# A change to a kernel

A Trainium2 kernel in raw Bass. Each change is traced through the code before it is run; then its result is given, and at the end why.

## The inputs

From the reference program:

~~~python
D_MODEL = 1024
BATCH = 1
SEQ = 1024
DEPTH = 1
D_SSM = D_MODEL // 2
SSM_GROUP = 16
N_SSM_GROUPS = D_SSM // SSM_GROUP
SSM_STATE = 64
HEAD_DIM = 64
D_ATTN = D_MODEL - D_SSM
N_HEADS = D_ATTN // HEAD_DIM
N_KV_HEADS = 2
GQA = N_HEADS // N_KV_HEADS
D_KV = N_KV_HEADS * HEAD_DIM
D_IN = D_SSM + D_ATTN + 6 * D_KV + 3 * N_HEADS
CMP_BLOCK = 32
CMP_STRIDE = 16
SEL_BLOCK = 64
SEL_TOPK = 16
N_LOCAL_BLOCKS = 2
WINDOW = 512
Q_BLOCK = 128
N_BUCKETS = 32
MAX_DISTANCE = 128
N_GROUPS = 4
EXPERTS_PER_GROUP = 8
TOPK_EXPERT = 2
D_EXPERT = D_MODEL // 4
EPS = 1e-6
NEG = -1e30
BIG = 1e9
kernel_name = 'hymba_s5_nsa_hier_moe_block'
~~~

## The kernel

This version passes the check below. Parts that the changes do not touch are left out, as marked.

~~~python
from contextlib import ExitStack
import numpy as np
import concourse.bass as bass
from concourse import mybir
F32 = mybir.dt.float32
I32 = mybir.dt.int32
ALU = mybir.AluOpType
ACT = mybir.ActivationFunctionType
AX = mybir.AxisListType
P = 128
T = 1024
D = 1024
NT = T // P
KD = D // P
EPS = 1e-6
MASKED = -1e30
GROUPS, GH, STATE, STEPS = 32, 16, 64, 8
GL = GROUPS // 2
CHUNKS = T // STEPS
HEADS, KV, HD = 8, 2, 64
GQA = HEADS // KV
# ... lines 22 to 27 left out
NG, EPG, E, DE = 4, 8, 32, 256
UN, WBUFS = 4, 5
FIXED = (0, 1, 2, 16, 17, 18)
RANKED, FULL = E // 2 - 3, 7
# ... lines 32 to 35 left out
DUMMY = T
# ... lines 37 to 41 left out
def bucket_of(dist):
    half = BUCKETS // 2
    n = np.maximum(dist, 0)
    nf = np.maximum(n, 1).astype(np.float32)
# ... lines 46 to 57 left out
def constants():
# ... lines 59 to 64 left out
    mats = {
# ... lines 66 to 69 left out
        "ones": np.ones((P, P)),
        "row": np.broadcast_to(q, (P, P)),
        "first8": np.broadcast_to(EPG - np.arange(EPG), (P, EPG)),
        "over": np.broadcast_to(P * np.arange(1, 9), (P, 8)),
        "token": 1.0 * (q[:, None] + P * np.arange(NT)[None, :]),
# ... lines 75 to 81 stand in the diff
    at, cols = {}, 0
    for name, a in mats.items():
        at[name] = (cols, a.shape[1])
        cols += a.shape[1]
    return np.concatenate([a for a in mats.values()], 1).astype(np.float32), at, tables
class Chain:
    def __init__(self, eng, sem, n=0):
        self.eng, self.sem, self.n = eng, sem, n
# ... lines 90 to 93 left out
    def note(self, ins):
        self.n += 1
        ins.then_inc(self.sem, 1)
    def sync(self):
        self.eng.wait_ge(self.sem, self.n)
def bc(ap, n, at):
    dims = [list(d) for d in ap.ap]
    dims.insert(at, [0, n])
    return bass.AP(tensor=ap.tensor, offset=ap.offset, ap=dims)
def stage_project(nc, d, m, psum, sem, sb):
# ... lines 104 to 113 left out
    rstd = sb("rstd", [P, NT])
# ... lines 115 to 132 left out
    x_in = m["tiles_in"]
# ... lines 134 to 141 left out
    exp_in, exp_out = m["exp_in"], m["exp_out"]
    chain_s = m["chain_s"]
    w_dmas = [4, 1, 5, 2]
    loads = [(512, 512), (1024, 512), (1536, 280), (0, 512)]
# ... lines 146 to 152 left out
    with nc.Block() as block:
# ... lines 154 to 253 left out
        def _(pe):
# ... lines 255 to 268 left out
                nc.tensor.matmul(psum[3], m["ones"], diag.rearrange("p i q -> p (i q)"), start=True, stop=True
                                 ).then_inc(scale_done, 1)
# ... lines 271 to 296 left out
            def job(k):
                kind, load, n, half, dst = jobs[k]
# ... lines 299 to 308 left out
                for c in range(KD):
# ... lines 310 to 313 left out
                    elif load == 3:
                        tok = ht[:, c, :].rearrange("p (c j) -> p j c", j=STEPS)[:, n]
# ... lines 316 to 394 left out
    V = nc.vector
# ... lines 396 to 404 left out
    V = nc.vector
    def tt(o, a, b, op):
        chain(V.tensor_tensor(o, a, b, op))
    def ts(o, a, s1, s2, o1, o2=None):
        if o2 is None:
            chain(V.tensor_scalar(o, a, s1, None, o1))
        else:
            chain(V.tensor_scalar(o, a, s1, s2, o1, o2))
# ... lines 413 to 537 left out
    for _ in range(3):
# ... lines 539 to 552 left out
    V = nc.vector
# ... lines 554 to 564 left out
    both = 2 * GH
# ... lines 566 to 580 left out
    chain_s = m["chain_s"]
# ... lines 582 to 587 left out
        dst = (ut[:, 4 * n:4 * n + 4] if n < 8 else
               m1[:, (n - 8) // 4, 4 * ((n - 8) % 4):4 * ((n - 8) % 4) + 4])
# ... lines 590 to 734 left out
            def tt(o, a, b, op):
                chain(V.tensor_tensor(o, a, b, op))
# ... lines 737 to 789 left out
    V = nc.vector
    rows_d = m["bias_rows"]
    flat = m["prob"].rearrange("p u n -> p (u n)")
# ... lines 793 to 799 left out
    hid = sb("hid", [HD, 2, P])
# ... lines 801 to 804 left out
    pos_in, zeroed = sem("cmp_pos_in"), sem("cmp_zeroed")
# ... lines 806 to 814 left out
    chain_s, act_s = m["chain_s"], sem("cmp_act_chain")
# ... lines 816 to 970 left out
def stage_attend(nc, d, m, psum, sem, sb):
    V = nc.vector
# ... lines 973 to 981 left out
    o_out, o_ready = m["o_out"], m["o_ready"]
    chain_s = m["chain_s"]
# ... lines 984 to 989 left out
    parts = [[(v, j) for v in range(KV) for j in range(len(brs))] for _, _, brs in units]
    passes = [0]
    for ps in parts:
        passes.append(passes[-1] + len(ps))
    def cols(u, v, j):
        return v * T + j * 512
    def pieces(u):
        c, _, brs = units[u]
# ... lines 998 to 1011 left out
    with nc.Block() as block:
# ... lines 1013 to 1050 left out
        def _(act):
            def exps(u, v):
                c, i, brs = units[u]
                for j, br in enumerate(brs):
                    n, at, h = len(blocks(c, br)) * P, cols(u, v, j), v * GQA + i
# ... lines 1056 to 1070 left out
        def _(pe):
# ... lines 1072 to 1105 left out
            def outputs(u):
# ... lines 1107 to 1113 left out
                where = {(v, j, n): at for at, (v, j, _, n, _) in enumerate(here)}
                for j, br in enumerate(brs):
                    vals = m["vs"] if br == 0 else m["vw"]
                    b = blocks(c, br)
                    for n, kb in enumerate(b):
                        for v in range(KV):
                            half, at = slice(v * HD, v * HD + HD), where[v, j, n]
# ... lines 1121 to 1133 left out
        def _(dve):
# ... lines 1135 to 1137 left out
            def biased(u):
# ... lines 1139 to 1142 left out
                if len(brs) == 2:
                    n = (c + 1) * P
                    for v in range(KV):
                        dve.wait_ge(qk_done, 2 * u + v + 1)
                        for j in range(2):
                            at = cols(u, v, j)
# ... lines 1149 to 1152 left out
                for v in range(KV):
                    dve.wait_ge(qk_done, 2 * u + v + 1)
                    at, bias = cols(u, v, 0), m["near"][:, v * GQA + i]
# ... lines 1156 to 1159 left out
                    else:
                        lowest(out[:, at:at + n], got, bias, 3.0e38, low[:, u % 2, v, 0:1]).then_inc(low_done, 1)
            def coefficients(u):
                c, i, brs = units[u]
                for br in brs:
                    dve.wait_ge(e_done, passes[u + 1])
# ... lines 1166 to 1187 left out
    return bass.AP(tensor=zeros.tensor, offset=zeros.offset, ap=[list(zeros.ap[0]), [last.offset - zeros.offset, 2], [1, n]])
def mix(nc, dve, m, psum, c, br):
    if c:
        dve.wait_ge(m["o_ready"] if br else m["o_half"], c)
    nc.vector.tensor_tensor(m["mix_tmp"][:, br], psum[6 + br], m["mix_bt"][:, br], ALU.mult).then_inc(m["o_out"], 1)
def add_branches(nc, gp, m, c):
    tile = (slice(None), slice(None), slice(c * P, c * P + P))
    for br in range(2):
        gp.wait_ge(m["o_out"], 2 * c + br + 1)
        if br:
            gp.wait_ge(m["o_half"], c + 1)
# ... lines 1199 to 1231 stand in the diff
                    load_down(nc, d, m, sp, loads[i][0][1], buffer_of(i))
                elif i < 6:
                    load_gate_up(nc, d, m, sp, loads[i - 4][0][1], buffer_of(i - 4))
# ... lines 1235 to 1238 left out
            sp.wait_ge(o_done, 2 * NT)
            for j in (2, 3):
                load_gate_up(nc, d, m, sp, loads[j][0][1], buffer_of(j))
            sp.wait_ge(t_out, 12)
            sp.wait_ge(m["x_stored"][1], 16 * 2)
# ... lines 1244 to 1255 stand in the diff
                n = 2 * i + half
                if n >= 4:
                    pe.wait_ge(x_done, n - 3)
                for k in range(KD):
# ... lines 1260 to 1262 left out
                ins.then_inc(o_done, 1)
# ... lines 1264 to 1273 left out
            def route(i):
                pe.wait_ge(t_out, 2 * i + 2)
                if i >= 2:
                    pe.wait_ge(l_out, i - 1)
                for k in range(KD):
# ... lines 1279 to 1284 stand in the diff
            project(0, 1)
            for i in range(NT):
                if i + 2 == NT:
                    pe.wait_ge(m["o_ready"], NT)
# ... lines 1289 to 1302 stand in the diff
                dst = m["x1"][:, i, half * 512:half * 512 + 512]
# ... lines 1304 to 1312 stand in the diff
                                       ALU.mult, ALU.add).then_inc(l_out, 1)
            def transposed(i):
                if i >= 2:
                    dve.wait_ge(l_done, i - 1)
                for half in range(2):
# ... lines 1318 to 1339 stand in the diff
    statics = [(c, [("fixed", e)], {e // half}) for c, e in enumerate(FIXED)]
    statics = [statics[k] for k in (0, 3, 1, 4, 2, 5)]
    singles = [(len(FIXED) + 2 * r + h, [("ranked", h, r)], {h}) for r in range(FULL) for h in range(2)]
    pairs = [(len(FIXED) + FULL + r, [("ranked", h, r) for h in range(2)], {0, 1}) for r in range(FULL, RANKED)]
    order = statics + [(singles if kind == "S" else pairs).pop(0) for kind in "SSPSSPSSPSSPSSPSSPSS"]
    assert not singles and not pairs and len(order) == COLS
    passes, loads = [], []
    for col, experts, halves in order:
        passes.append((col, list(range(len(loads), len(loads) + len(experts))), halves))
        loads += [(what, len(passes) - 1) for what in experts]
    return passes, loads
# ... lines 1351 to 1359 left out
def stage_moe(nc, d, m, psum, sem, sb, out):
    V = nc.vector
    passes, loads = plan()
    NP = len(passes)
# ... lines 1364 to 1385 stand in the diff
    rank = sb("rank", [P, 2, RANKED])
    paired = sb("paired", [P, 2, RANKED])
    place = sb("place", [P, 2, RANKED])
    col = sb("col", [P, E])
    cap = sb("cap", [P, E])
    adj = sb("adj", [P, E])
# ... lines 1392 to 1394 left out
    ovbase = sb("ovbase", [P, E])
    cm = sb("cm", [P, 2 * NT, 8])
# ... lines 1397 to 1415 stand in the diff
    rstd = sb("rstd3", [P, NT])
    newton = sb("newton3", [P, 4])
    last_in = [(t, 48) for t in m["tiles_in"]] + [(sem(f"x_last{n}"), 16) for n in range(NT // 2)]
    ss_done, root_done, o_done, out_stored = sem("ss3_done"), sem("root3_done"), sem("o_done3"), sem("out_stored")
    last_rows = m["x_rows"].rearrange("(i p) n -> i p n", p=P)
    out_rows = out[0].rearrange("(i p) n -> i p n", p=P)
    limits = []
    nth = [sum(buffer_of(i) == buffer_of(j) for i in range(j + 1)) for j in range(len(loads))]
    gathered = [sum(i % UN == n % UN for i in range(n + 1)) for n in range(NP)]
    over_w = 1 + max(nth[j] for j in range(len(loads)) if buffer_of(j) == 0)
# ... lines 1426 to 1434 stand in the diff
        gp.wait_ge(s["y_dve"], n + 1)
        if n and halves & passes[n - 1][2]:
            gp.wait_ge(stored[(n - 1) % 2], 16 * ((n - 1) // 2 + 1))
        nc.gpsimd.indirect_dma_start(m["x_rows"], bass.IndirectOffsetOnAxis(m["tok"][:, at:at + 1], 0), y[:, n % 2], None,
                                     bounds_check=limits[0], oob_is_err=False, compute_op=ALU.add).then_inc(stored[n % 2], 16)
    def pe_x(pe, n, b, wait):
        for part in range(2):
            if wait:
                pe.wait_ge(s["x_out"], 2 * n - 1 + part)
# ... lines 1444 to 1456 left out
    def pe_hid(pe, n, p):
        pe.wait_ge(s["hid"], n + 1)
# ... lines 1459 to 1462 left out
    def pe_down(pe, n, bufs, p, wait):
        pe.wait_ge(s["h_out"], n + 1)
# ... lines 1465 to 1468 left out
        for part in range(2):
# ... lines 1470 to 1475 left out
    def act_gate(act, n, p):
        act.wait_ge(s["gu"], n + 1)
        nc.scalar.activation(act_g[:, p], psum[2 + p][:, 0:DE], ACT.Silu).then_inc(s["act"], 1)
# ... lines 1479 to 1481 left out
    def act_y(act, n, p, before):
        act.wait_ge(s["y_done"], n + 1)
        if before is not None:
            act.wait_ge(stored[p], before)
        nc.scalar.copy(y[:, p, 0:512], psum[6]).then_inc(s["y_act"], 1)
    def dve_x(dve, n, p):
        for part in range(2):
            dve.wait_ge(s["x_t"], 2 * n + 1 + part)
            V.tensor_tensor(xt[:, p, 4 * part:4 * part + 4], psum[part].rearrange("p (k q) -> p k q", k=4),
                            bc(m["g2"][:, 4 * part:4 * part + 4], P, 2), ALU.mult).then_inc(s["x_out"], 1)
    def dve_hid(dve, n, at, p):
        dve.wait_ge(s["act"], n + 1)
        V.scalar_tensor_tensor(hid[:, p], act_g[:, p], m["slot_coef"][:, bass.ds(at, 1)], psum[2 + p][:, DE:2 * DE],
                               ALU.mult, ALU.mult).then_inc(s["hid"], 1)
    def dve_y(dve, n, p, before):
        dve.wait_ge(s["y_done"], n + 1)
        if before is not None:
            dve.wait_ge(stored[p], before)
# ... lines 1500 to 1510 left out
    with nc.Block() as block:
        @block.sync
        def _(sp):
            for j in range(WBUFS, len(loads)):
                what, n = loads[j]
                if j == len(FIXED):
                    sp.wait_ge(ids_ready, 1)
                if what[0] == "fixed":
                    e = what[1]
                else:
                    at = what[1] * RANKED + what[2]
                    e = sp.value_load(m["ids"][0:1, at:at + 1], min_val=0, max_val=E - 1)
                sp.wait_ge(s["gu"], loads[j - WBUFS][1] + 1)
                load_gate_up(nc, d, m, sp, e, buffer_of(j))
# ... lines 1525 to 1531 stand in the diff
                sp.wait_ge(s["y_done"], NP + k)
                load_gate_up(nc, d, m, sp, e, 0)
# ... lines 1534 to 1536 left out
            sp.wait_ge(stored[1], 16 * (NP // 2))
            sp.wait_ge(stored[0], 16 * extra + 16 * over_st)
            for i in range(NT):
                sp.dma_start(m["x1"][:, i], last_rows[i]).then_inc(last_in[i][0], 16)
            for i in range(NT):
                sp.wait_ge(o_done, i + 1)
                sp.dma_start(out_rows[i], m["x1"][:, i]).then_inc(out_stored, 16)
# ... lines 1544 to 1558 stand in the diff
            for n in range(NP):
                if UN <= n + 2 < NP:
                    if n + 2 == len(FIXED):
                        gp.wait_ge(lists_ready, 1)
                    gp.wait_ge(s["x_t"], 2 * (n + 2 - UN) + 2)
# ... lines 1564 to 1567 left out
            def over(k):
                for p in range(2):
                    gp.wait_ge(stored[p], 16 * (NP // 2))
                nc.gpsimd.tensor_copy(tok_o[:], m["tok"][:, bass.ds(k + COLS, 1)]).then_inc(s["tok"], 1)
                gp.wait_ge(s["tok"], k + 1)
                gp.sem_inc(s["let_go"], 1)
                nc.gpsimd.indirect_dma_start(xg[:, 0], None, m["xn_rows"], bass.IndirectOffsetOnAxis(tok_o[:], 0),
                                             bounds_check=limits[0], oob_is_err=False).then_inc(x_in[0], 16)
                gp.wait_ge(s["y_act"], k + NP + 1)
                gp.wait_ge(s["y_dve"], k + NP + 1)
                gp.sem_inc(s["let_go"], 1)
                nc.gpsimd.indirect_dma_start(m["x_rows"], bass.IndirectOffsetOnAxis(tok_o[:], 0), y[:, 0], None,
                                             bounds_check=limits[0], oob_is_err=False, compute_op=ALU.add).then_inc(stored[0], 16)
                gp.wait_ge(stored[0], 16 * k + 16 * over_st + 16)
# ... lines 1582 to 1590 stand in the diff
                    act_y(act, n - 1, (n - 1) % 2, rows_out(n - 1))
                act_hid(act, n, n % 2)
# ... lines 1593 to 1599 left out
            for q in range(NT // 2):
                for i in (2 * q, 2 * q + 1):
                    act.wait_ge(*last_in[i])
                    nc.scalar.activation(y[:, i % 2], m["x1"][:, i], ACT.Square, accum_out=ss[:, i:i + 1]).then_inc(ss_done, 1)
                act.wait_ge(ss_done, 2 * q + 2)
                nc.scalar.activation(root[:, 2 * q:2 * q + 2], ss[:, 2 * q:2 * q + 2], ACT.Sqrt, bias=m["eps"], scale=1.0 / D
# ... lines 1606 to 1625 stand in the diff
                for j in passes[n][1]:
                    pe.wait_ge(w_in[buffer_of(j)], 32 * nth[j])
                pe_gu(pe, n, bufs, n % 2)
                if n + 1 < NP:
                    pe.wait_ge(x_in[(n + 1) % UN], 16 * gathered[n + 1])
                    pe_x(pe, n + 1, (n + 1) % UN, True)
                if n:
                    for j in passes[n - 1][1]:
                        pe.wait_ge(wd_in[buffer_of(j)], 16 * nth[j])
# ... lines 1635 to 1642 stand in the diff
            def over_tile(k):
                pe.wait_ge(x_in[0], 16 * k + 16 * over_x)
# ... lines 1645 to 1652 left out
        def _(dve):
            chain = Chain(dve, chain_s, m["chained"])
            def tt(o, a, b, op):
                chain(V.tensor_tensor(o, a, b, op))
            def ts(o, a, v, op, v2=None, op2=None):
                chain(V.tensor_scalar(o, a, v, v2, op) if op2 is None else V.tensor_scalar(o, a, v, v2, op, op2))
            def stt(o, a, v, b, op, op2):
# ... lines 1660 to 1708 stand in the diff
                    V.tensor_tensor(row_hot[:, n:n + 4], bc(c[name][:, n:n + 4], P, 2), bc(m["row"], 4, 1), ALU.is_equal
                                    ).then_inc(hot_ready, 1)
            def take_list(c0, c1):
                w = c1 - c0
# ... lines 1713 to 1724 stand in the diff
                stt(key[:], cnt[:], float(E), m["tie"], ALU.mult, ALU.add)
                tt(wins[:], bc(by_half(key), RANKED, 2), bc(by_half(key), RANKED, 3), ALU.is_gt)
                reduce(rank[:], wins[:], ALU.add)
# ... lines 1728 to 1733 left out
                dve.sem_inc(ids_ready, 1)
# ... lines 1735 to 1754 left out
                chain(V.tensor_tensor_scan(ovend[:], m["ones"][:, 0:E], nov[:], 0.0, ALU.mult, ALU.add))
# ... lines 1756 to 1777 left out
                hot = tile_hot[:, :, 1]
# ... lines 1779 to 1781 left out
                tt(tile_hot[:, :, 0], hot, bc(c["val"], w, 2), ALU.mult)
                yield
                for k in range(2):
                    part = slice(k * NT, k * NT + NT)
# ... lines 1786 to 1795 left out
            parts = rest()
# ... lines 1797 to 1801 left out
            for n in range(NP):
# ... lines 1803 to 1806 left out
                    dve_y(dve, n - 1, (n - 1) % 2, rows_out(n - 1))
# ... lines 1808 to 1814 stand in the diff
                    some(5)
# ... lines 1816 to 1821 left out
            for q in range(NT // 2):
                pair = slice(2 * q, 2 * q + 2)
                dve.wait_ge(root_done, q + 1)
# ... lines 1825 to 1831 stand in the diff
        psum = [banks[:, i * 512:(i + 1) * 512] for i in range(8)]
        def sem(name):
            return ctx.enter_context(nc.semaphore(name))
        def allocator(stack):
            return lambda name, shape, dt=F32: stack.enter_context(nc.sbuf_tensor(name, shape, dt))
        def stage(fn, *args):
            with ExitStack() as own:
                fn(nc, d, m, psum, sem, allocator(own), *args)
        keep = allocator(ctx)
        consts, at, _ = constants()
# ... lines 1842 to 1851 left out
        m["tok"] = keep("tok", [P, COLS + SLOT_TILES_EXTRA], I32)[:]
        m["bias_rows"] = nc.dram_tensor("bias_rows", (HEADS, BIAS_COLS), F32, kind="Internal").ap()
        m["xn_rows"] = nc.dram_tensor("xn_rows", (T, D), F32, kind="Internal").ap()
        m["x_rows"] = nc.dram_tensor("x_rows", (T, D), F32, kind="Internal").ap()
# ... lines 1856 to 1861 stand in the diff
        m["w_in"], m["wd_in"] = [sem(f"e_w{n}") for n in range(WBUFS)], [sem(f"e_wd{n}") for n in range(WBUFS)]
        with ExitStack() as most:
            shared = allocator(most)("shared", [P, 24 * 1024])
            used = 0
            def part(pattern, width, **sizes):
# ... lines 1867 to 1897 left out
            with ExitStack() as attn:
# ... lines 1899 to 1913 left out
                m["mix_bt"] = keep("mix_bt", [P, 2, 512])
                m["o_out"], m["o_half"], m["o_ready"] = sem("o_out"), sem("o_half"), sem("o_ready")
                with ExitStack() as scored:
                    bias = allocator(scored)("bias", [P, 512 + HEADS * BIAS_W])
# ... lines 1918 to 1927 stand in the diff
def kernel(**inputs):
# ... lines 1929 to 1931 left out
    consts, _, tables = constants()
# ... lines 1933 to 1940 left out
~~~

## The check

Each version is built for the chip and then run in the instruction-level simulator with its race detector on. The run must end, and the outputs must be finite and agree with the reference within bounds. A version can fail by a data race, a semaphore race, a deadlock, NaN or inf, wrong values, a read of memory that it has not written, or a refusal by the build. The simulator fills memory that was never written with NaN and refuses most reads of bytes that still belong to an earlier tile. The race detector takes semaphore waits and drains, with what follows from them, as order. Queue order serves between TensorE's matmuls and transposes, except in the row-tile case below; on another engine it does not order a compute instruction's write after an earlier compute instruction's read, whatever the distance. It also counts as data races, when nothing orders them, two engines on one PSUM bank and 32-partition quadrant, reads included; two matmuls from different row tiles of one tiling mode into one bank and quadrant; and two Pool instructions in which different Q7 cores both read or both write the same 16 partitions, the cores being counted from each operand's start partition. A wait on an engine's compute instruction covers its earlier compute instructions. Most reads of SBUF or PSUM bytes last written under another tensor's name are refused, padding included.

## Change 1, to the kernel above

~~~diff
--- before.py
+++ after.py
@@ -75,7 +75,6 @@
         "tie": np.broadcast_to(E - 1.0 - np.arange(E), (P, E)),
         "first": np.broadcast_to(np.repeat([len(FIXED), len(FIXED) + 1], RANKED), (P, 2 * RANKED)),
         "back": np.broadcast_to(np.repeat([FULL, FULL - 1], RANKED), (P, 2 * RANKED)),
-        "carry": np.broadcast_to((np.arange(E * NT) % NT > 0) * 1.0, (P, E * NT)),
         "eps": np.full((P, 1), EPS),
         "seen": (q[:, None] >= CMP_BLOCK - 1) * 1.0,
     }
@@ -1199,33 +1198,76 @@
         out = (m["oat"], m["at"])[br][tile]
         nc.gpsimd.tensor_tensor(out, m["oat"][tile], m["mix_tmp"][:, br].rearrange("p (b q) -> p b q", b=GQA), ALU.add
                                 ).then_inc(m[("o_half", "o_ready")[br]], 1)
+def routing_tiles(sb):
+    r = {n: sb("r_" + n, [P, NT]) for n in "gmax gsum l1 l2 x inv ms".split()}
+    r["gsel"] = sb("gsel", [P, NT, NG])
+    r["gt"] = sb("gt", [P, NT, NG])
+    r["le"] = sb("le", [P, NT, EPG])
+    r["lt"] = sb("lt", [P, NT, EPG])
+    r["lw"] = sb("lw", [P, 3, NG, EPG])
+    r["oh"] = sb("oh", [P, 2, NT, EPG])
+    r["pick"] = sb("pick", [P, 2, NT, E])
+    r["sel"] = sb("sel", [P, NT, E])
+    r["cum"] = sb("cum", [P, NT, E])
+    r["prod"] = sb("prod", [P, 2, NT, E])
+    r["ch"] = {n: sb("c_" + n, [P, 2, NT]) for n in "pos val q col adj ov m main row t".split()}
+    r["pos"], r["cnt"] = sb("pos", [P, NT, E]), sb("cnt", [P, E])
+    r["first_hot"] = sb("first_hot", [P, 2, NT, 2, len(FIXED)])
+    return r
+def gather_rows(nc, m, n, at, last_row):
+    nc.gpsimd.indirect_dma_start(m["xg"][:, n % UN], None, m["xn_rows"], bass.IndirectOffsetOnAxis(m["tok"][:, at:at + 1], 0),
+                                 bounds_check=last_row, oob_is_err=False).then_inc(m["rows_in"][n % UN], 16)
+def last_row_register(gp, name):
+    r = gp.alloc_register(name)
+    gp.reg_mov(r, T - 1)
+    return gp.snap(r, min_val=0, max_val=T - 1)
 def stage_out(nc, d, m, psum, sem, sb):
     V = nc.vector
-    xn = sb("xn2", [P, 2, D])
+    xn = [m["mix_bt"][:].rearrange("p b n -> p (b n)"), m["mix_tmp"][:].rearrange("p b n -> p (b n)")]
     h2t = sb("h2t", [P, 2, KD, P])
     junk = sb("junk", [P, D])
     ss = sb("ss2", [P, NT])
     root = sb("root2", [P, NT])
     rstd = sb("rstd2", [P, NT])
     newton = sb("newton2", [P, 2])
+    row_hot = sb("first_rows", [P, 2, NT, P])
+    r = m["route"]
+    pick, sel, cum, prod, ch = r["pick"], r["sel"], r["cum"], r["prod"], r["ch"]
+    first_hot = r["first_hot"]
+    nf = len(FIXED)
+    pos_ps = psum[0][:, 0:NT * E]
+    cnt_ps = psum[0][:, NT * E:NT * E + E]
+    list_ps = [psum[1][:, 0:nf], psum[2][:, 0:nf]]
     o_done, x_done, ss_done, root_done = sem("o_done"), sem("x1_done"), sem("ss2_done"), sem("root2_done")
     xn_ready, stored = sem("xn2_ready"), m["xn_stored"]
     t_done, t_out, l_done, l_out = sem("t2_done"), sem("t2_out"), sem("l_done"), sem("l_out")
+    cum_ready, pos_done, hot_ready = sem("cum_ready"), sem("pos_done"), sem("first_hot_ready")
+    list_done, first_ready, zeroed = m["list_done"], sem("first_ready"), sem("xg_zeroed")
+    exp_in, exp_out = m["exp_in"], m["exp_out"]
     chain_s = m["chain_s"]
-    _, loads = plan()
+    passes, loads = plan()
     xn_rows = m["xn_rows"].rearrange("(i p) n -> i p n", p=P)
     x_rows = m["x_rows"].rearrange("(i p) n -> i p n", p=P)
     with nc.Block() as block:
         @block.gpsimd
         def _(gp):
             add_branches(nc, gp, m, NT - 1)
+            last_row = last_row_register(gp, "last_row_first")
+            gp.wait_ge(o_done, 2 * NT)
+            nc.gpsimd.memset(m["xg"], 0.0).then_inc(zeroed, 1)
+            gp.wait_ge(zeroed, 1)
+            for k in range(2):
+                gp.wait_ge(stored[k], 16 * NT // 2)
+            gp.wait_ge(first_ready, 1)
+            for n in range(2):
+                gather_rows(nc, m, n, passes[n][0], last_row)
         @block.sync
         def _(sp):
             for i in range(NT):
                 sp.wait_ge(x_done, 2 * i + 2)
                 sp.dma_start(x_rows[i], m["x1"][:, i]).then_inc(m["x_stored"][max(0, i // 2 - 1)], 16)
                 sp.wait_ge(xn_ready, i + 1)
-                sp.dma_start(xn_rows[i], xn[:, i % 2]).then_inc(stored[i % 2], 16)
+                sp.dma_start(xn_rows[i], xn[i % 2]).then_inc(stored[i % 2], 16)
                 if i == 0:
                     sp.wait_ge(m["o_ready"], NT)
                 if i < 4:
@@ -1244,12 +1286,19 @@
             load_down(nc, d, m, sp, loads[4][0][1], buffer_of(4))
         @block.scalar
         def _(act):
+            def powers(t0, t1, n):
+                act.wait_ge(exp_in, 2 + n)
+                nc.scalar.activation(r["gt"][:, t0:t1], r["gt"][:, t0:t1], ACT.Exp).then_inc(exp_out, 1)
+                nc.scalar.activation(r["x"][:, t0:t1], r["x"][:, t0:t1], ACT.Exp).then_inc(exp_out, 1)
             for i in range(NT):
                 act.wait_ge(x_done, 2 * i + 2)
                 nc.scalar.activation(junk[:], m["x1"][:, i], ACT.Square, accum_out=ss[:, i:i + 1]).then_inc(ss_done, 1)
                 act.wait_ge(ss_done, i + 1)
                 nc.scalar.activation(root[:, i:i + 1], ss[:, i:i + 1], ACT.Sqrt, bias=m["eps"], scale=1.0 / D
                                      ).then_inc(root_done, 1)
+                if i == NT - 2:
+                    powers(0, 6, 1)
+            powers(6, NT, 2)
         @block.tensor
         def _(pe):
             def project(i, half):
@@ -1279,6 +1328,22 @@
                     ins = nc.tensor.matmul(psum[6 + i % 2][:, 0:NG + E], h2t[:, i % 2, k], m["rw"][:, k],
                                            start=k == 0, stop=k == KD - 1)
                 ins.then_inc(l_done, 1)
+            def positions(t0, t1, n):
+                pe.wait_ge(cum_ready, n)
+                dst = pos_ps[:, t0 * E:t1 * E]
+                nc.tensor.matmul(dst, m["after"], sel[:, t0:t1].rearrange("p i e -> p (i e)"), start=True, stop=False)
+                ins = nc.tensor.matmul(dst, m["ones"], cum[:, t0:t1].rearrange("p i e -> p (i e)"), start=False, stop=True)
+                if t1 == NT:
+                    ins = nc.tensor.matmul(cnt_ps, m["ones"], cum[:, NT - 1], start=True, stop=True)
+                ins.then_inc(pos_done, 1)
+            def slots(part, t0, t1, n):
+                pe.wait_ge(hot_ready, n)
+                for i in range(t0, t1):
+                    for k in range(2):
+                        ins = nc.tensor.matmul(list_ps[part], row_hot[:, k, i], first_hot[:, k, i, part],
+                                               start=k + i == 0, stop=k == 1 and i == NT - 1)
+                if t1 == NT:
+                    ins.then_inc(list_done, 1)
             pe.wait_ge(m["wout_in"], 48)
             pe.wait_ge(m["r_in"], 16 * 8)
             project(0, 0)
@@ -1289,14 +1354,24 @@
                 if i + 1 < NT:
                     project(i + 1, 0)
                 transposes(i)
+                if i + 2 == NT:
+                    positions(0, 6, 1)
                 if i + 1 < NT:
                     project(i + 1, 1)
                 route(i)
+            slots(0, 0, 6, 1)
+            positions(6, NT, 2)
+            slots(0, 6, NT, 2)
+            slots(1, 0, NT, 3)
         @block.vector
         def _(dve):
             chain = Chain(dve, chain_s, m["chained"])
             dve.wait_ge(m["x_in"], 16)
             dve.wait_ge(m["r_in"], 16 * 8)
+            def tt(o, a, b, op):
+                chain(V.tensor_tensor(o, a, b, op))
+            def reduce(o, a, op):
+                chain(V.tensor_reduce(o, a, axis=AX.X, op=op))
             def residual(i, half):
                 n = 2 * i + half
                 dve.wait_ge(o_done, n + 1)
@@ -1304,9 +1379,11 @@
                 V.tensor_tensor(dst, dst, psum[n % 4], ALU.add).then_inc(x_done, 1)
             def normalise(i):
                 inverse_root(nc, chain, rstd[:, i:i + 1], root[:, i:i + 1], ss[:, i:i + 1], newton)
+                if i == 1:
+                    dve.wait_ge(m["o_ready"], NT)
                 if i >= 2:
                     dve.wait_ge(stored[i % 2], 16 * (i // 2))
-                V.tensor_scalar(xn[:, i % 2], m["x1"][:, i], rstd[:, i:i + 1], None, ALU.mult).then_inc(xn_ready, 1)
+                V.tensor_scalar(xn[i % 2], m["x1"][:, i], rstd[:, i:i + 1], None, ALU.mult).then_inc(xn_ready, 1)
             def logits(i):
                 dve.wait_ge(l_done, i + 1)
                 V.scalar_tensor_tensor(m["logits"][:, i], psum[6 + i % 2][:, 0:NG + E], rstd[:, i:i + 1], m["rb"][:],
@@ -1318,22 +1395,114 @@
                     dve.wait_ge(t_done, 2 * i + half + 1)
                     V.tensor_tensor(h2t[:, i % 2, 4 * half:4 * half + 4], psum[4 + half].rearrange("p (k q) -> p k q", k=4),
                                     bc(m["g2"][:, 4 * half:4 * half + 4], P, 2), ALU.mult).then_inc(t_out, 1)
+            def top(o, l, t, n, best, ms):
+                w = o.shape[1]
+                reduce(best, l, ALU.max)
+                tt(t, l, bc(best, n, 2), ALU.is_equal)
+                tt(t, t, bc(m["first8"][:, 0:n], w, 1), ALU.mult)
+                reduce(ms, t, ALU.max)
+                tt(o, t, bc(ms, n, 2), ALU.is_equal)
+            def choose(t0, t1):
+                at, w = slice(t0, t1), t1 - t0
+                dve.wait_ge(l_out, t1)
+                lg = m["logits"][:, at, 0:NG]
+                lx = m["logits"][:, at, NG:].rearrange("p i (g e) -> p i g e", g=NG)
+                gsel, gt, le, lt, oh = r["gsel"][:, at], r["gt"][:, at], r["le"][:, at], r["lt"][:, at], r["oh"][:, :, at]
+                gmax, l1, l2, ms = (r[n][:, at] for n in ("gmax", "l1", "l2", "ms"))
+                lw = r["lw"][:, 0:w]
+                top(gsel, lg, gt, NG, gmax, ms)
+                tt(lw, lx, bc(gsel, EPG, 3), ALU.mult)
+                reduce(le, lw.rearrange("p i g e -> p i e g"), ALU.add)
+                top(oh[:, 0], le, lt, EPG, l1, ms)
+                chain(V.scalar_tensor_tensor(le, oh[:, 0], MASKED, le, ALU.mult, ALU.add))
+                top(oh[:, 1], le, lt, EPG, l2, ms)
+                for k in range(2):
+                    chain.note(V.tensor_tensor(pick[:, k, at].rearrange("p i (g e) -> p i g e", g=NG), bc(gsel, EPG, 3),
+                                               bc(oh[:, k], NG, 2), ALU.mult))
+                chain.sync()
+                tt(sel[:, at], pick[:, 0, at], pick[:, 1, at], ALU.add)
+                for i in range(t0, t1):
+                    if i:
+                        tt(cum[:, i], cum[:, i - 1], sel[:, i], ALU.add)
+                    else:
+                        chain(V.tensor_copy(cum[:, 0], sel[:, 0]))
+            def differences(t0, t1):
+                at = slice(t0, t1)
+                tt(r["gt"][:, at], m["logits"][:, at, 0:NG], bc(r["gmax"][:, at], NG, 2), ALU.subtract)
+                tt(r["x"][:, at], r["l2"][:, at], r["l1"][:, at], ALU.subtract)
+                dve.sem_inc(exp_in, 1)
+            def places(t0, t1):
+                at = slice(t0, t1)
+                where = pos_ps.rearrange("p (i e) -> p i e", e=E)[:, at]
+                tt(prod[:, :, at], pick[:, :, at], bc(where, 2, 1), ALU.mult)
+                reduce(ch["pos"][:, :, at], prod[:, :, at], ALU.add)
+                chain.note(V.tensor_tensor(row_hot[:, :, at], bc(ch["pos"][:, :, at], P, 3), bc(bc(m["row"], t1 - t0, 1), 2, 1),
+                                           ALU.is_equal))
+            def marked(t0, t1, part, factor):
+                at = slice(t0, t1)
+                for h in range(2):
+                    fixed = pick[:, :, at].rearrange("p k i (h x) -> p k i h x", h=2)[:, :, :, h, 0:nf // 2]
+                    chain.note(V.tensor_tensor(first_hot[:, :, at, part, h * nf // 2:h * nf // 2 + nf // 2], fixed,
+                                               bc(factor, nf // 2, 3), ALU.mult))
+            def weights(t0, t1):
+                at = slice(t0, t1)
+                reduce(r["gsum"][:, at], r["gt"][:, at], ALU.add)
+                chain(V.scalar_tensor_tensor(r["inv"][:, at], r["x"][:, at], 1.0, r["gsum"][:, at], ALU.add, ALU.mult))
+                chain(V.reciprocal(m["coef"][:, at, 0], r["inv"][:, at]))
+                tt(m["coef"][:, at, 1], m["coef"][:, at, 0], r["x"][:, at], ALU.mult)
+            def early():
+                dve.wait_ge(pos_done, 1)
+                places(0, 6)
+                marked(0, 6, 0, ch["val"][:, :, 0:6])
+                dve.wait_ge(exp_out, 6)
+                weights(0, 6)
+                marked(0, 6, 1, m["coef"][:, 0:6].rearrange("p i k -> p k i"))
+                chain.sync()
+                dve.sem_inc(hot_ready, 1)
             mix(nc, dve, m, psum, NT - 1, 1)
             residual(0, 0)
             residual(0, 1)
+            chain(V.tensor_scalar(ch["val"][:], bc(m["token"], 2, 1), -float(DUMMY), None, ALU.add))
             for i in range(NT):
                 if i + 1 < NT:
                     dve.wait_ge(root_done, i + 1)
                     normalise(i)
                     residual(i + 1, 0)
                     transposed(i)
+                    if i + 2 == NT:
+                        early()
                     residual(i + 1, 1)
                 else:
                     transposed(i)
                     dve.wait_ge(root_done, i + 1)
                     normalise(i)
                 logits(i)
-            dve.wait_ge(l_out, NT)
+                if i == 2:
+                    choose(0, 3)
+                if i == 5:
+                    choose(3, 6)
+                    dve.sem_inc(cum_ready, 1)
+                    differences(0, 6)
+            choose(6, NT)
+            dve.sem_inc(cum_ready, 1)
+            marked(6, NT, 0, ch["val"][:, :, 6:])
+            differences(6, NT)
+            dve.wait_ge(pos_done, 2)
+            places(6, NT)
+            chain.sync()
+            dve.sem_inc(hot_ready, 1)
+            chain(V.tensor_copy(r["pos"][:].rearrange("p i e -> p (i e)"), pos_ps))
+            chain(V.tensor_copy(r["cnt"][:], cnt_ps))
+            dve.wait_ge(list_done, 1)
+            chain(V.tensor_scalar(m["tok"][:, 0:nf], list_ps[0], float(DUMMY), None, ALU.add))
+            dve.sem_inc(first_ready, 1)
+            dve.wait_ge(exp_out, 8)
+            weights(6, NT)
+            marked(6, NT, 1, m["coef"][:, 6:].rearrange("p i k -> p k i"))
+            chain.sync()
+            dve.sem_inc(hot_ready, 1)
+            dve.wait_ge(list_done, 2)
+            chain(V.tensor_copy(m["slot_coef"][:, 0:nf], list_ps[1]))
             m["chained"] = chain.n
 def plan():
     half = E // 2
@@ -1364,22 +1533,8 @@
     COLS_ALL = COLS + SLOT_TILES_EXTRA
     half = E // 2
     ranked = slice(half - RANKED, half)
-    s1 = {n: sb("r_" + n, [P, NT]) for n in "gmax gsum l1 l2 x inv ms".split()}
-    gsel = sb("gsel", [P, NT, NG])
-    gt = sb("gt", [P, NT, NG])
-    le = sb("le", [P, NT, EPG])
-    lt = sb("lt", [P, NT, EPG])
-    lw = sb("lw", [P, NT, NG, EPG])
-    oh = sb("oh", [P, 2, NT, EPG])
-    pick = sb("pick", [P, 2, NT, E])
-    sel = sb("sel", [P, E, NT])
-    cum = sb("cum", [P, E, NT])
-    cnt = sb("cnt", [P, E])
-    pos = sb("pos", [P, NT, E])
-    prod = sb("prod", [P, 2, NT, E])
-    ch = {n: sb("c_" + n, [P, 2, NT]) for n in "pos val q col adj ov m main row t".split()}
+    pick, prod, ch, pos, cnt = (m["route"][n] for n in ("pick", "prod", "ch", "pos", "cnt"))
     row_hot = m["spare"].rearrange("p (n q) -> p n q", n=2 * NT)
-    first_hot = sb("first_hot", [P, 2 * NT, 2, len(FIXED)])
     tile_hot = sb("tile_hot", [P, 2 * NT, 2, COLS_ALL - len(FIXED)])
     key = sb("key", [P, E])
     wins = sb("wins", [P, 2, RANKED, RANKED])
@@ -1397,19 +1552,14 @@
     ovt = sb("ovt", [P, OVER_IDS, E])
     ovid = sb("ovid", [P, OVER_IDS])
     wgu, wd, xg = m["wgu"], m["wd"], m["xg"]
-    xt = sb("xt", [P, 2, KD, P])
-    act_g = sb("act_g", [P, 2, DE])
-    hid = sb("hid_e", [P, 2, DE])
+    xt, act_g, hid, y = m["xt"], m["act_g"], m["hid"], m["y"]
     hidt = sb("hidt", [P, 2, 2, P])
-    y = sb("y_e", [P, 2, D])
     tok_o = sb("tok_o", [P, 1], I32)
-    chain_s, exp_in, exp_out = m["chain_s"], m["exp_in"], m["exp_out"]
-    zeroed, fg_in = sem("xg_zeroed"), sem("fg_in")
-    cum_ready, pos_done, hot_ready, list_done = sem("cum_ready"), sem("pos_done"), sem("hot_ready"), sem("list_done")
-    first_ready, lists_ready, ids_ready = sem("first_ready"), sem("lists_ready"), sem("ids_ready")
+    chain_s, fg_in, hot_ready, list_done = m["chain_s"], sem("fg_in"), sem("hot_ready"), m["list_done"]
+    lists_ready, ids_ready = sem("lists_ready"), sem("ids_ready")
     s = {n: sem("e_" + n) for n in "x_t x_out gu act hid h_t h_out y_done y_act y_dve tok let_go".split()}
     w_in, wd_in = m["w_in"], m["wd_in"]
-    x_in = [sem(f"e_x{n}") for n in range(UN)]
+    x_in = m["rows_in"]
     stored = [sem(f"e_st{n}") for n in range(2)]
     ss = sb("ss3", [P, NT])
     root = sb("root3", [P, NT])
@@ -1426,9 +1576,7 @@
     over_x = 1 + max(gathered[n] for n in range(0, NP, UN))
     over_st = (NP + 1) // 2
     def gather(n):
-        nc.gpsimd.indirect_dma_start(xg[:, n % UN], None, m["xn_rows"],
-                                     bass.IndirectOffsetOnAxis(m["tok"][:, passes[n][0]:passes[n][0] + 1], 0),
-                                     bounds_check=limits[0], oob_is_err=False).then_inc(x_in[n % UN], 16)
+        gather_rows(nc, m, n, passes[n][0], limits[0])
     def scatter(gp, n):
         at, _, halves = passes[n]
         gp.wait_ge(s["y_act"], n + 1)
@@ -1525,7 +1673,9 @@
                 sp.wait_ge(s["y_done"], loads[j - WBUFS][1] + 1)
                 load_down(nc, d, m, sp, e, buffer_of(j))
                 if j == 2 * WBUFS:
-                    sp.dma_start(m["fg"][:], bc(d["final_g"], P, 0)).then_inc(fg_in, 16)
+                    for k in range(2):
+                        sp.wait_ge(m["xn_stored"][k], 16 * NT // 2)
+                    sp.dma_start(m["fg"], bc(d["final_g"], P, 0)).then_inc(fg_in, 16)
             sp.wait_ge(fg_in, 16)
             def load_over(k):
                 e = sp.value_load(m["ovid"][0:1, bass.ds(k, 1)], min_val=0, max_val=E - 1)
@@ -1544,15 +1694,8 @@
             sp.wait_ge(out_stored, 16 * NT)
         @block.gpsimd
         def _(gp):
-            nc.gpsimd.memset(m["xg"][:], 0.0).then_inc(zeroed, 1)
-            r = gp.alloc_register("last_row")
-            gp.reg_mov(r, T - 1)
-            limits.append(gp.snap(r, min_val=0, max_val=T - 1))
-            gp.wait_ge(zeroed, 1)
-            for k in range(2):
-                gp.wait_ge(m["xn_stored"][k], 16 * NT // 2)
-            gp.wait_ge(first_ready, 1)
-            for n in range(UN):
+            limits.append(last_row_register(gp, "last_row"))
+            for n in range(2, UN):
                 gather(n)
             for n, tiles in enumerate((4, 2, 2)):
                 gp.wait_ge(m["x_stored"][n], 16 * tiles)
@@ -1582,9 +1725,6 @@
             tiles_over(gp, over)
         @block.scalar
         def _(act):
-            act.wait_ge(exp_in, 3)
-            nc.scalar.activation(gt[:], gt[:], ACT.Exp).then_inc(exp_out, 1)
-            nc.scalar.activation(s1["x"][:], s1["x"][:], ACT.Exp).then_inc(exp_out, 1)
             for n in range(NP):
                 act_gate(act, n, n % 2)
                 if n:
@@ -1606,20 +1746,15 @@
                                      ).then_inc(root_done, 1)
         @block.tensor
         def _(pe):
-            def slots(hot, w):
+            def slots():
+                w = COLS_ALL - len(FIXED)
                 for n in range(2 * NT):
                     if n % 4 == 0:
-                        pe.wait_ge(hot_ready, n // 4 + (1 if hot is first_hot else 5))
-                    ins = nc.tensor.matmul(psum[4][:, 0:2 * w], row_hot[:, n], hot[:, n].rearrange("p w t -> p (w t)"),
+                        pe.wait_ge(hot_ready, n // 4 + 1)
+                    ins = nc.tensor.matmul(psum[4][:, 0:2 * w], row_hot[:, n], tile_hot[:, n].rearrange("p w t -> p (w t)"),
                                            start=n == 0, stop=n == 2 * NT - 1)
                 ins.then_inc(list_done, 1)
-            pe.wait_ge(cum_ready, 1)
-            nc.tensor.matmul(psum[0][:, 0:NT * E], m["after"], sel[:].rearrange("p e i -> p i e"), start=True, stop=False)
-            nc.tensor.matmul(psum[0][:, 0:NT * E], m["ones"], cum[:].rearrange("p e i -> p i e"), start=False, stop=True)
-            nc.tensor.matmul(psum[1][:, 0:E], m["ones"], cum[:, :, NT - 1], start=True, stop=True).then_inc(pos_done, 1)
-            slots(first_hot, len(FIXED))
             pe.wait_ge(x_in[0], 16)
-            pe.wait_ge(first_ready, 1)
             pe_x(pe, 0, 0, False)
             for n in range(NP):
                 bufs = [buffer_of(j) for j in passes[n][1]]
@@ -1635,8 +1770,8 @@
                     pe_down(pe, n - 1, [buffer_of(j) for j in passes[n - 1][1]], (n - 1) % 2, n > 1)
                 pe_hid(pe, n, n % 2)
                 if n == LISTS_AT:
-                    pe.wait_ge(s["h_out"], n + 1)
-                    slots(tile_hot, COLS_ALL - len(FIXED))
+                    pe.wait_ge(s["h_out"], n)
+                    slots()
             for j in passes[-1][1]:
                 pe.wait_ge(wd_in[buffer_of(j)], 16 * nth[j])
             pe_down(pe, NP - 1, [buffer_of(j) for j in passes[-1][1]], (NP - 1) % 2, True)
@@ -1660,49 +1795,7 @@
                 chain(V.scalar_tensor_tensor(o, a, v, b, op, op2))
             def reduce(o, a, op):
                 chain(V.tensor_reduce(o, a, axis=AX.X, op=op))
-            def top(o, l, t, n, best):
-                reduce(best, l, ALU.max)
-                tt(t, l, bc(best, n, 2), ALU.is_equal)
-                tt(t, t, bc(m["first8"][:, 0:n], NT, 1), ALU.mult)
-                reduce(s1["ms"][:], t, ALU.max)
-                tt(o, t, bc(s1["ms"][:], n, 2), ALU.is_equal)
-            lg = m["logits"][:, :, 0:NG]
-            lx = m["logits"][:, :, NG:].rearrange("p i (g e) -> p i g e", g=NG)
-            top(gsel[:], lg, gt[:], NG, s1["gmax"][:])
-            tt(lw[:], lx, bc(gsel[:], EPG, 3), ALU.mult)
-            reduce(le[:], lw[:].rearrange("p i g e -> p i e g"), ALU.add)
-            top(oh[:, 0], le[:], lt[:], EPG, s1["l1"][:])
-            ts(lt[:], oh[:, 0], MASKED, ALU.mult)
-            tt(le[:], le[:], lt[:], ALU.add)
-            top(oh[:, 1], le[:], lt[:], EPG, s1["l2"][:])
-            for k in range(2):
-                chain.note(V.tensor_tensor(pick[:, k].rearrange("p i (g e) -> p i g e", g=NG), bc(gsel[:], EPG, 3),
-                                           bc(oh[:, k], NG, 2), ALU.mult))
-            chain.sync()
-            tt(sel[:].rearrange("p e i -> p i e"), pick[:, 0], pick[:, 1], ALU.add)
-            chain(V.tensor_tensor_scan(cum[:].rearrange("p e i -> p (e i)"), m["carry"], sel[:].rearrange("p e i -> p (e i)"),
-                                       0.0, ALU.mult, ALU.add))
-            dve.sem_inc(cum_ready, 1)
-            tt(gt[:], lg, bc(s1["gmax"][:], NG, 2), ALU.subtract)
-            tt(s1["x"][:], s1["l2"][:], s1["l1"][:], ALU.subtract)
-            dve.sem_inc(exp_in, 1)
-            ts(ch["val"][:], bc(m["token"], 2, 1), -float(DUMMY), ALU.add)
-            dve.wait_ge(exp_out, 6)
-            reduce(s1["gsum"][:], gt[:], ALU.add)
-            stt(s1["inv"][:], s1["x"][:], 1.0, s1["gsum"][:], ALU.add, ALU.mult)
-            chain(V.reciprocal(m["coef"][:, :, 0], s1["inv"][:]))
-            tt(m["coef"][:, :, 1], m["coef"][:, :, 0], s1["x"][:], ALU.mult)
-            flat = "p k i -> p (k i)"
-            c = {n: t[:].rearrange(flat) for n, t in ch.items()}
-            fixed = pick[:].rearrange("p k i (h x) -> p (k i) h x", h=2)[:, :, :, 0:3]
-            hot = first_hot[:].rearrange("p n w (h x) -> p n w h x", h=2)
-            chain.note(V.tensor_tensor(hot[:, :, 0], fixed, bc(bc(c["val"], 2, 2), 3, 3), ALU.mult))
-            for k in range(2):
-                part = slice(k * NT, k * NT + NT)
-                chain.note(V.tensor_tensor(hot[:, part, 1], fixed[:, part], bc(bc(m["coef"][:, :, k], 2, 2), 3, 3), ALU.mult))
-            dve.wait_ge(pos_done, 1)
-            tt(prod[:], pick[:], bc(psum[0][:, 0:NT * E].rearrange("p (i e) -> p i e", e=E), 2, 1), ALU.mult)
-            reduce(ch["pos"][:], prod[:], ALU.add)
+            c = {n: t[:].rearrange("p k i -> p (k i)") for n, t in ch.items()}
             dve.wait_ge(m["x_stored"][2], 16 * 2)
             def row_hots(name):
                 for n in range(0, 2 * NT, 4):
@@ -1713,12 +1806,6 @@
                 chain.note(V.tensor_scalar(m["tok"][:, c0:c1], psum[4][:, 0:w], float(DUMMY), None, ALU.add))
                 chain.note(V.tensor_copy(m["slot_coef"][:, c0:c1], psum[4][:, w:2 * w]))
                 chain.sync()
-            row_hots("pos")
-            chain(V.tensor_copy(pos[:].rearrange("p i e -> p (i e)"), psum[0][:, 0:NT * E]))
-            chain(V.tensor_copy(cnt[:], psum[1][:, 0:E]))
-            dve.wait_ge(list_done, 1)
-            take_list(0, len(FIXED))
-            dve.sem_inc(first_ready, 1)
             def by_half(t):
                 return t[:].rearrange("p (h x) -> p h x", h=2)[:, :, ranked]
             def rest():
@@ -1808,7 +1895,7 @@
                 if n == LISTS_AT:
                     for _ in parts:
                         pass
-                    dve.wait_ge(list_done, 2)
+                    dve.wait_ge(list_done, 3)
                     take_list(len(FIXED), COLS_ALL)
                     dve.sem_inc(lists_ready, 1)
                 else:
@@ -1825,7 +1912,7 @@
                 inverse_root(nc, chain, rstd[:, pair], root[:, pair], ss[:, pair], newton)
                 for i in (2 * q, 2 * q + 1):
                     x = m["x1"][:, i]
-                    V.scalar_tensor_tensor(x, x, rstd[:, i:i + 1], m["fg"][:], ALU.mult, ALU.mult).then_inc(o_done, 1)
+                    V.scalar_tensor_tensor(x, x, rstd[:, i:i + 1], m["fg"], ALU.mult, ALU.mult).then_inc(o_done, 1)
 def build(nc, d, out):
     with ExitStack() as ctx:
         banks = ctx.enter_context(nc.psum_tensor("banks", [P, 8 * 512], F32))
@@ -1856,6 +1943,7 @@
         m["x_stored"] = [sem(f"x_rows_stored{n}") for n in range(3)]
         m["wout_in"], m["x_in"], m["r_in"] = sem("wout_in"), sem("x_back_in"), sem("router_in")
         m["chain_s"] = sem("chain")
+        m["list_done"], m["rows_in"] = sem("list_done"), [sem(f"e_x{n}") for n in range(UN)]
         m["exp_in"], m["exp_out"] = sem("exp_in"), sem("exp_out")
         m["tiles_in"] = [sem(f"x_tiles{n}_in") for n in range(NT // 2)]
         m["xn_stored"] = [sem("xn_even_stored"), sem("xn_odd_stored")]
@@ -1918,10 +2006,13 @@
                     m["zeros"], m["near"] = bias[:, 0:512], bias[:, 512:].rearrange("p (h k) -> p h k", h=HEADS)
                     stage(stage_compress)
                     stage(stage_attend)
+                m["route"] = routing_tiles(allocator(attn))
+                m["xg"], m["y"] = m["wout"][:, 0:UN], m["wout"][:, UN:UN + 2]
+                m["xt"] = m["wout"][:, UN + 2:UN + 4].rearrange("p b (k q) -> p b k q", k=KD)
+                m["act_g"], m["hid"] = (m["mix_bt"][:, n].rearrange("p (b f) -> p b f", b=2) for n in range(2))
+                m["fg"] = m["mix_tmp"][:].rearrange("p b n -> p (b n)")
                 stage(stage_out)
-            m["xg"] = allocator(most)("xg", [P, UN, D])
-            m["fg"] = allocator(most)("fg", [P, D])
-            stage(stage_moe, out)
+                stage(stage_moe, out)
 INPUTS = ['x', 'norm1_g', 'norm2_g', 'final_g', 'w_in', 'w_out', 'ssm_a_re', 'ssm_a_im', 'ssm_b_re', 'ssm_b_im',
           'ssm_c_re', 'ssm_c_im', 'ssm_d', 'ssm_log_dt', 'ssm_w_glu', 'cmp_pos', 'cmp_w1', 'cmp_w2', 'rel_bias',
           'router_g_w', 'router_g_b', 'router_e_w', 'router_e_b', 'exp_w_gate', 'exp_w_up', 'exp_w_down']
~~~

### Trace

**Step 1. Hunks in order.**
- Constants: `carry` goes.
- `routing_tiles`: the routing tensors, now shared; `cum` and `sel` become `[P, NT, E]`, `lw` has 3 tiles. `gather_rows` and `last_row_register` are helpers.
- `stage_out` head: `xn` becomes `mix_bt`/`mix_tmp`; `row_hot` is added; banks 0, 1, 2 hold positions, counts and two lists; new semaphores.
- gpsimd: memset of `xg`, gathers 0 and 1. sync: `xn[i % 2]`.
- scalar: `powers`. tensor: `positions`, `slots`.
- vector: `choose`, `differences`, `places`, `marked`, `weights`, `early`.
- `stage_moe`: early routing removed, `xt`, `act_g`, `hid`, `y` aliased, `list_done` now waited to 3, the list matmuls wait `h_out` n rather than n+1, `fg` load gated.
- `build`: aliases in `wout` and the mix tensors; `stage_moe` moves inside `attn`.

**Step 2. `xn` over the mix tensors.** Can normalise(0) overwrite `mix_bt` while `mix` reads it? Both are on DVE, and the chained `ch["val"]` instruction lies between; its completion wait covers the earlier `mix`. Pool reads `mix_tmp` in `add_branches`; normalise(1) has `dve.wait_ge(m["o_ready"], NT)`. That increment needs only `mix(..., NT - 1, 1)`, issued first, so no cycle. For i=2, `stored[0]` ≥ 16; for i=7, `stored[1]` ≥ 48. Each is the full count of the stores before it.

**Step 3. Banks 0 to 3.** `project(i, half)` uses bank n%4. positions(0,6) stands at i=6, after project(7,0), n=14, bank 2. Bank 0 last held n=12, read by residual(6,0) in DVE trip 5. `cum_ready`=1 comes at the end of that trip, after chained instructions. Bank 1 held n=13, also read in trip 5; `slots(0, ...)` needs `hot_ready` 1, later still. Bank 2 held n=14, read by residual(7,0) before `early()`. project(7,1) is bank 3. The banks are free when taken.

**Step 4. Accumulation flags.** positions(6,8) uses `start=True` in bank 0, where columns 0:192 already hold results. The Trainium skill's PSUM page says that flag clears written bits over the bank, not data. Columns 0:192 are complete by then. Columns 192:256 get start, then accumulate, and only afterwards does the count matmul (256:288) clear bits again. List 0 starts only at k=i=0 in bank 1; no other start hits bank 1 before i=6,7 accumulate. List 1 is in bank 2. Sums hold.

**Step 5. Does PE write bank 0 while DVE reads it?** `places(0, 6)` reads after `pos_done` 1. The next bank 0 write waits `cum_ready` 2, issued after choose(6,8), whose chained waits cover that read. The whole-bank copies follow `pos_done` 2, and no later `stage_out` matmul touches bank 0.

**Step 6. Cycle at i=6.** DVE `early()` waits `pos_done` 1 and `exp_out` 6. PE reaches positions after project(7,0) (x_done ≥ 11) and transposes(6); `cum_ready` 1 is already set. ACT reaches `powers(0, 6, 1)` after root 6, which needs x_done 14, given in DVE trip 5. It waits `exp_in` 3. Old code waited 3 after one increment and `exp_out` 6 after two, so the entry values are 2 and 4; the new targets 3, 4 and 6, 8 fit. At the tail, PE order is slots(0,0,6) on hot 1, positions on cum 2, slots on hot 2, then hot 3. DVE gives cum 2, waits pos 2, gives hot 2, waits list 1, waits exp 8, gives hot 3, waits list 2. No cycle.

**Step 7. Values and shapes.** choose widths are 3, 3, 2; `lw` holds 3. `cum` by repeated adds gives the inclusive sum that the scan gave, since `carry` was zero at i=0. `top` uses `o.shape[1]`=w for `first8`. The fused masked update equals the two old operations. `marked` writes columns 3h:3h+3 from experts 16h+0..2, matching FIXED, and its operands are `[P,2,w,3]`. `row_hot` is `[P,2,w,128]`, partition plus three dimensions. Each product has at most one PSUM tensor. `first_hot` is filled for i 0:6 and 6:8 in both parts before its reader. The parts are complete.

**Step 8. In-place Exp on `gt` and `x`.** Could choose(6,8) overwrite what ACT reads? ACT holds tiles 0:6 and DVE writes 6:8. choose(3,6) finishes before `differences(0, 6)`. The byte ranges are disjoint.

**Step 9. Aliases in `wout`.** xg is blocks 0:4, y 4:6, xt 6:8, eight blocks of 1024. Pool waits `o_done` 16, the last project matmul, before memset, then `zeroed`, both `xn_stored` at 64 and `first_ready`. Memory written is the same tensor name. Whether the weight buffers loaded after `o_done` overlap `wout` is not shown by the allocation lines, which are left out. `act_g` and `hid` in `mix_bt`: ACT writes after `gu` 1, which follows gather 0, which follows both store counts. `fg` waits the stores itself. Ordered even without a barrier.

**Step 10. Start of `stage_moe`.** Gathers 0 and 1 increment `rows_in[0]` and `rows_in[1]`, and 2 and 3 follow, so `gathered` is unchanged. PE no longer waits `first_ready`, but `x_in[0]` 16 implies it, and the bank 0 and 1 copies precede it. Bank 2's list is read before DVE does `dve_x(0)`, which the first gate/up matmul needs.

**Step 11. `h_out` at LISTS_AT.** slots writes bank 4, right after `pe_hid(n)`. If pass n's transposes lie in bank 4, the weaker wait lets the list overwrite them before they are copied. By the `2 + p` pattern, transposes would use bank 4+p, so an odd LISTS_AT leaves bank 4 holding pass n-1, for which `h_out` n is exact. The value of LISTS_AT and the body of `pe_hid` are left out; this stays open, without a printed fault. `list_done` 3 is right after 1 and 2, and the new `hot_ready` runs 1 to 4.

**Step 12. Space and names.** xg+y+xt is 32 KiB, exactly `wout`; act_g+hid is 4 KiB, `fg` 4 KiB. The move replaces like with like; what else `attn` holds is left out. `row_hot`'s 8 KiB replaces the old `xn`. Semaphores net about one more.

**Step 13. Forecast.** No printed line shows a fault. The riskiest new access is the xg memset over `wout`, closed by `gp.wait_ge(o_done, 2 * NT)`; the bank 4 list is the chief remaining doubt, then space. A pass is the more likely result.

Verdict before the run: it passes the check (chance of passing: 75 in 100).

### Result

The version passed the check.

## Why change 1 passed

A near version failed with a data race:

~~~text
PsumBankConflict: PSUM bank conflict (core 0): PE WRITE(banks) and the earlier DVE READ(banks) both use PSUM bank 6, partitions 0-31, and nothing orders them: the earlier instruction is DVE instruction #952 and engine PE is only synchronized with DVE instructions through #951.
Prior Instruction I-6187 : DVE TensorTensor wait:S[pos_done]>=1 out=[dt.float32@prod_set:[[512, 128], [256, 2], [1, 192]]] in=[dt.float32@pick_set:[[512, 128], [256, 2], [1, 192]], dt.float32@banks_set+3328:[[4096, 128], [0, 2], [1, 192]]] op=AluOpType.mult  update:S[chain]++1
[cut]
~~~

From that version to this one (the hunks that bear on the fault; 7 others are left out):

~~~diff
--- before.py
+++ after.py
@@ -1235,7 +1236,7 @@
     first_hot = r["first_hot"]
     nf = len(FIXED)
-    pos_ps = m["pos_ps"]
-    list_ps = psum[7][:, 288:288 + 2 * nf]
-    batches = [(0, 3), (3, 6), (6, NT)]
+    pos_ps = psum[0][:, 0:NT * E]
+    cnt_ps = psum[0][:, NT * E:NT * E + E]
+    list_ps = [psum[1][:, 0:nf], psum[2][:, 0:nf]]
     o_done, x_done, ss_done, root_done = sem("o_done"), sem("x1_done"), sem("ss2_done"), sem("root2_done")
     xn_ready, stored = sem("xn2_ready"), m["xn_stored"]
@@ -1948,5 +1945,4 @@
         m["chain_s"] = sem("chain")
         m["list_done"], m["rows_in"] = sem("list_done"), [sem(f"e_x{n}") for n in range(UN)]
-        m["pos_ps"], m["cnt_ps"] = psum[6][:, 256:512], psum[7][:, 256:256 + E]
         m["exp_in"], m["exp_out"] = sem("exp_in"), sem("exp_out")
         m["tiles_in"] = [sem(f"x_tiles{n}_in") for n in range(NT // 2)]
~~~

The easiest break is the first read of the position results. `early()` runs `places(0, 6)` on DVE at i = 6, just before PE goes on to `route(6)`.

In the near version `pos_ps` was `psum[6][:, 256:512]`. The message's `banks_set+3328` is 6·512 + 256, and 192 columns are six tiles of 32. `route(6)` writes `psum[6 + i % 2]`, also bank 6. Its waits, `t_out` ≥ 14 and `l_out` ≥ 5, are both met by DVE instructions issued before `early()`. So PE was ordered only through #951, likely the second `transposed(6)` write, and not through the #952 read. The PE write is likely that of `route(6)`, as its instruction is cut from the message. Disjoint columns do not help: the checker, and the PSUM page of the Trainium skill, count bank and quadrant.

Here `pos_ps = psum[0][:, 0:NT * E]`. After `positions(0, 6, 1)` PE writes bank 3 (`project(7, 1)`), bank 6 (`route(6)`), banks 4 and 5 (likely, transposes), bank 7 and bank 1. Bank 0 is next written by `positions(6, NT, 2)`, behind `pe.wait_ge(cum_ready, n)` with n = 2. That increment follows the chained `choose(6, NT)`, so it covers the `places` read. The copies to `r["pos"]` and `r["cnt"]` precede `first_ready`, hence gather 0 and the first `pe_x`.

On a chip. No chip run of this version is shown, and a pass in the simulator leaves that open.

The trace in hindsight. The forecast was right. Step 5 decided it: the bank 0 read is covered by `cum_ready` 2. Steps 3 and 10 close the banks before and after. Step 13 instead called the `xg` memset the riskiest access; the near run shows the position bank is where it broke.

Step 5's "whole-bank copies" is false: they read columns 0:288 of 512, and nothing turns on it.

Steps 9 and 12 rested on the left-out shape of `wout`, step 11 on a guess at `LISTS_AT` and the `pe_hid` bank. The result settles, for the simulator and build, the open doubts on bank 4, on space and on weight buffers overlapping `wout`.

To carry over. When a result is placed in a PSUM bank and read by another engine, list that bank's next TensorE write and check that its wait is met only after the read, disjoint columns of the bank included.
